# A change to a kernel

A Trainium2 kernel in Tile. Each change is traced through the code before it is run; then its result is given, and at the end why.

## The inputs

From the reference program:

~~~python
D_MODEL = 1024
BATCH = 1
SEQ = 256
DEPTH = 1
CTX_LEN = 256
GRID_W = 64
GLA_HEADS = 4
GLA_DK = 128
GLA_DV = 256
GLA_RANK = 16
GLA_TAU = 16.0
GLA_CHUNK = 64
GLA_QK = GLA_HEADS * GLA_DK
GLA_V = GLA_HEADS * GLA_DV
RET_HEADS = 4
RET_DK = 128
RET_DV = 256
RET_CHUNK = 128
RET_QK = RET_HEADS * RET_DK
RET_V = RET_HEADS * RET_DV
ROPE_BASE = 10000.0
N_GROUPS = 4
EXPERTS_PER_GROUP = 8
N_EXPERTS = N_GROUPS * EXPERTS_PER_GROUP
TOP_K = 2
EXPERT_FF = 256
MOE_BLOCK = 128
NORM_EPS = 1e-6
IN_SPLITS = (GLA_QK, GLA_QK, GLA_V, GLA_V, GLA_RANK, GLA_RANK,
             RET_QK, RET_QK, RET_V, RET_V, D_MODEL, D_MODEL)
IN_WIDTH = sum(IN_SPLITS)
HEAD_DIM = 64
ROPE_THETA = 10000.0
EPS = 1e-6
ATTN_SCALE = HEAD_DIM ** -0.5
Q_BLOCK = 128
DSA_HEADS = 8
DSA_Q_RANK = 256
DSA_KV_RANK = 128
IDX_HEADS = 8
IDX_DIM = 64
IDX_SCALE = IDX_HEADS ** -0.5 * IDX_DIM ** -0.5
DSA_TOPK_MAX = 256
NSA_HEADS = 8
NSA_KV_HEADS = 2
NSA_GROUP = NSA_HEADS // NSA_KV_HEADS
CMP_BLOCK = 32
def setup_inputs(seed=0):
    out = dict(first_inputs(seed))
    for name, value in second_inputs(seed + 1).items():
        if name != "x":
            out[name + "_2"] = value
    return out
def setup_inputs(seed=0):
    import zlib
    import numpy as np
    out = dict(_drawn_inputs(seed))
    spreads = {}
    factors = {'b_router_group': 8.0,
     'b_router_expert': 2.759,
     'norm1_g_2': 2.772,
     'dsa_cq_g_2': 3.261,
     'dsa_ckv_g_2': 8.0,
     'idx_k_ln_g_2': 3.867,
     'idx_k_ln_b_2': 4.706,
     'dsa_qn_g_2': 8.0,
     'dsa_kn_g_2': 8.0,
     'nsa_cmp_pe_2': 8.0,
     'nsa_qn_g_2': 8.0,
     'nsa_kn_g_2': 8.0,
     'norm2_g_2': 8.0,
     'mem_norm_g_2': 8.0,
     'xq_norm_g_2': 8.0,
     'xk_norm_g_2': 8.0,
     'norm3_g_2': 9.602}
    for name, (base, spread) in spreads.items():
        noise = np.random.default_rng([zlib.crc32(name.encode()), seed]).standard_normal(out[name].shape)
        drawn = base * np.exp(spread * noise) if base else spread * noise
        out[name] = __import__('jax').numpy.asarray(drawn.astype(out[name].dtype))
    for name, factor in factors.items():
        out[name] = (out[name] * factor).astype(out[name].dtype)
    return out
~~~

## The kernel

This version passes the check below. Parts that the changes do not touch are left out, as marked.

~~~python
import math
from contextlib import ExitStack, nullcontext
import numpy as np
import concourse.bass as bass
import concourse.tile as tile
from concourse import mybir
F32 = mybir.dt.float32
F32R = mybir.dt.float32r
U8 = mybir.dt.uint8
I32 = mybir.dt.int32
AF = mybir.ActivationFunctionType
ALU = mybir.AluOpType
# ... lines 13 to 15 left out
T = 256
# ... lines 17 to 19 left out
FIXED = 8
# ... lines 21 to 29 left out
        self.at, self.parts, self.n = {}, [], 0
    def add(self, name, a):
        a = np.asarray(a, dtype=np.float32).reshape(128, -1)
        self.at[name] = (self.n, a.shape[1])
# ... lines 34 to 36 left out
        return np.ascontiguousarray(np.concatenate(self.parts, axis=1))
# ... lines 38 to 89 left out
    same = np.tile(np.eye(32, dtype=np.float32), (4, 4))
# ... lines 91 to 110 left out
    for nm in ('norm1', 'norm2', 'norm3'):
# ... lines 112 to 115 left out
    for nm in ('dsa_qn_g', 'nsa_qn_g'):
# ... lines 117 to 131 left out
    slot = np.zeros((128, 2, 2, 4))
# ... lines 133 to 204 left out
    at = {'smalls': pk.at, 'mconst': mk.at, 'const2': ck.at}
# ... lines 206 to 211 left out
class Kern:
    def __init__(self, tc, I, out, at, dump=None):
        self.tc, self.nc, self.I, self.out, self.at = tc, tc.nc, I, out, at
# ... lines 215 to 224 left out
        return (pool or self.ring).tile([128, 2048], F32, tag="w", name="wt")
    def load_w(self, name, *idx, pool=None):
        t = self.wtile(pool)
        src = self.I[name]
        for i in idx:
            src = src[i]
        self.nc.sync.dma_start(out=t, in_=src)
        return t
    def split(self, src, n=1024, into=None, after=(None, None), engine=None):
        nc = self.nc
        hi, lo = into or [self.hl.tile([128, n], F32R, tag=p, name=p) for p in ("hi", "lo")]
# ... lines 236 to 240 left out
    def w_step(self, k, parts, streams, outs, off=0):
        nc = self.nc
        hi, lo = parts[k // 4]
# ... lines 244 to 251 left out
    def x_step(self, k, parts, streams, outs):
        nc = self.nc
        hi, lo = parts[k // 4]
        c = slice(k % 4 * 256, k % 4 * 256 + 256)
        for (xh, xl), ps in zip(streams, outs):
# ... lines 257 to 262 left out
    def proj_w(self, name, i, streams, tag="ps", off=0, wt=None, parts=None, lows=(None, None)):
        wt = self.load_w(name, i) if wt is None else wt
        outs = [self.bank("pw", tag) for _ in streams]
        parts = parts or []
# ... lines 267 to 271 left out
    def proj_w2(self, name, idx, stream, tags, off=0):
        wts = [self.load_w(name, i) for i in idx]
        outs = [self.bank("pw", t) for t in tags]
        parts = [[], []]
# ... lines 276 to 281 left out
    def proj_x(self, name, i, streams, tag="ps", wt=None, parts=None, lows=(None, None)):
        wt = self.load_w(name, i) if wt is None else wt
        outs = [self.bank("px", tag) for _ in streams]
        parts = parts or []
        for k in range(8):
            if k // 4 == len(parts):
                parts.append(self.split(wt[:, k * 256:(k + 4) * 256], engine=lows[k // 4]))
            self.x_step(k, parts, streams, outs)
        return outs
# ... lines 291 to 296 left out
    def parts_chunk(self, src, c, gain, hi, lo, off=0, tag=None):
        nc = self.nc
        ps = self.bank("tp", tag or "tp")
# ... lines 300 to 303 left out
        for kk in range(2):
# ... lines 305 to 308 left out
            last = nc.scalar.mul(hi[:, d, :], p, g), nc.vector.scalar_tensor_tensor(lo[:, d, :], p, g, hi[:, d, :].bitcast(F32), op0=ALU.mult, op1=ALU.subtract)
# ... lines 310 to 323 left out
    def run(self, upto=3):
        tc, nc = self.tc, self.nc
        with ExitStack() as es:
# ... lines 327 to 329 left out
            self.ring = ent(tc.tile_pool(name="ring", bufs=3))
# ... lines 331 to 340 left out
            R = dict(side="right", reuse_waits="tile")
# ... lines 342 to 364 left out
                            with tc.tile_pool(name="b2", bufs=1, **R) as P:
# ... lines 366 to 379 left out
        ps = self.bank("ada", "tp")
# ... lines 381 to 427 left out
    def mixer(self, PA, PB, PC):
        tc, nc, I = self.tc, self.nc, self.I
# ... lines 430 to 448 left out
        wada, wt = [], [self.wtile() for _ in range(3)]
# ... lines 450 to 458 left out
        wlr, same = wlrs[:, 0:256].rearrange("p (k n) -> p k n", k=8), wlrs[:, 256:384]
# ... lines 460 to 463 left out
        def normed(r, src, tag, last=None):
# ... lines 465 to 472 left out
            for t in range(2):
                last = v.tensor_scalar(xn[:, t, :], src[:, t, :], rs[:, t:t + 1], None, op0=ALU.mult).ins
            hf = tb([128, 8, 256], tag, name="hf")
# ... lines 476 to 489 left out
        last = normed(1, cx, "M1")
# ... lines 491 to 503 left out
        parts = [[], [], []]
        outs = [[self.bank(("pw", "pw", "px")[i]) for _ in range(2)] for i in range(3)]
        def chunk(c, after=None):
# ... lines 507 to 514 left out
            for r in range(2):
                hf = xT[r]
                for k in (2 * c, 2 * c + 1):
                    if r and k % 2:
                        nc.scalar.activation(hf[:, k, :], hf[:, k, :], AF.Identity, scale=sA[:, k, r:r + 1], bias=ada[:, k, r:r + 1])
                    else:
                        (nc.gpsimd if r else v).tensor_scalar(hf[:, k, :], hf[:, k, :], sA[:, k, r:r + 1], ada[:, k, r:r + 1],
                                                              op0=ALU.mult, op1=ALU.add)
                a = nc.scalar.copy(S[r][0][:, s, :], hf[:, s, :]).ins
                b = v.tensor_tensor(S[r][1][:, s, :], hf[:, s, :], S[r][0][:, s, :].bitcast(F32), op=ALU.subtract).ins
            return a, b
        def part(i, hh, after=(None, None)):
            parts[i].append(self.split(wt[i][:, hh * 1024:(hh + 1) * 1024], into=places[2 * i + hh], after=after,
                                       engine=nc.gpsimd if (i, hh) == (1, 1) else None))
        def products(c, i):
            for k in (2 * c, 2 * c + 1):
                (self.x_step if i == 2 else self.w_step)(k, parts[i], [SC, SL], outs[i])
        part(0, 0)
        last = chunk(0, self.low)
        with tc.issue_after(last[0]):
            for evac in evacs:
                evac()
        part(1, 0, last)
        products(0, 0)
        last = chunk(1)
        products(0, 1)
        products(1, 0)
        part(2, 0, last)
        part(0, 1, last)
        last = chunk(2)
# ... lines 545 to 547 left out
        part(1, 1, last)
# ... lines 549 to 556 left out
        for kk in range(2):
            for j in range(4):
                k = kk * 4 + j
                for r, hf in ((0, lhf), (1, chf)):
                    nc.tensor.matmul(lr_ps[32 * j:32 * j + 32, r * 256:(r + 1) * 256], lhsT=wlr[:, k, :],
                                     rhs=hf[:, k, :], start=kk == 0 and r == 0, stop=kk == 1 and r == 1)
# ... lines 563 to 568 left out
        nc.gpsimd.tensor_tensor(lrwx[64:128], lrw[64:128], lrwx[64:128].bitcast(F32), op=ALU.subtract)
        nc.scalar.copy(lrx, lr_all)
        for a in (32, 96):
            v.tensor_tensor(lrx[a:a + 32], lr_all[a:a + 32], lrx[a:a + 32].bitcast(F32), op=ALU.subtract)
# ... lines 573 to 588 left out
        gate = nc.gpsimd.memset(xcc[:, :, 0:1], 0.0).ins
# ... lines 590 to 593 left out
        def vproj(base, names, tags, done=None):
# ... lines 595 to 597 left out
            for c in range(4):
                pc, pl = done if done and c == 0 else self.proj_x('w1', base + c, [SC, SL], lows=(None, None) if base == 4 else (PO, None))
                nc.scalar.copy(b[:, :, c * 256:(c + 1) * 256], pc.rearrange("p (t n) -> p t n", t=2))
                v.tensor_copy(a[:, :, c * 256:(c + 1) * 256], pl.rearrange("p (t n) -> p t n", t=2))
                yield
# ... lines 603 to 622 left out
        def sums(r):
            for i in range(8):
                v.tensor_tensor_scan(xx[r][:, i, 1:257], mn[r][:, i, :], xx[r][:, i, 1:257], 0.0, op0=ALU.add, op1=ALU.subtract)
        sums(0)
        self.dump("xcl", xcl[:, :, 0:257])
        for c in range(2):
            pl, = self.proj_w('w1', 2 + c, [SL])
            late = nc.scalar.mul(QK[:, 2 * c:2 * c + 2, 0, :], pl.rearrange("p (h t) -> p h t", h=2), 128.0 ** -0.5).ins
        def gla_states():
# ... lines 632 to 634 left out
            for d in range(2):
# ... lines 636 to 647 left out
                yield
# ... lines 649 to 651 left out
            yield
        def gla_levels():
            STs, SXs, qxs = [], [], []
            for hp in range(2):
# ... lines 656 to 660 left out
                for li, w in enumerate([128] + LEVELS + [0]):
                    if w:
# ... lines 663 to 672 left out
                        sub(Ev[:, :, 0, :, w:], xFs[:, :, :, w:], mF, op=ALU.subtract)
                        sub(Ev[:, :, 0, :, :w], mB, xB0[:, :, :, :w], op=ALU.subtract)
                        sub(Ev[:, :, 1, :, :w], mF, xFs[:, :, :, :w], op=ALU.subtract)
                        sub(Ev[:, :, 1, :, w:], xB0[:, :, :, w:], mB, op=ALU.subtract)
# ... lines 677 to 694 left out
                    yield
# ... lines 696 to 698 left out
        def gla_out():
# ... lines 700 to 702 left out
            for hp in range(2):
# ... lines 704 to 708 left out
                for h in range(2):
                    v.tensor_scalar(qx[:, 1, h, :], xB[:, h, 0:256], xB[:, h, 256:257], None, op0=ALU.subtract)
# ... lines 711 to 713 left out
                for i in range(2):
# ... lines 715 to 729 left out
                    yield
            self.dump("og", og)
            st['rg'] = self.rstd(ssg.rearrange("p a b -> p (a b)"), 8, 1.0 / 256, "rsg")
        def ret():
# ... lines 734 to 746 left out
            yield
# ... lines 748 to 750 left out
            yield
            rQ, rK, rvl = st['rQ'], st['rK'], st['rvl']
            for u in (rK, rQ):
# ... lines 754 to 761 left out
                yield
# ... lines 763 to 767 left out
            for j in range(2):
# ... lines 769 to 775 left out
                yield
            orr = st['orr'] = ta([128, 2, D], "O8", name="orr")
            mv = st['mv'] = self.small.tile([128, 4, 2, 2], F32, tag="mv", name="mv", bufs=1)
            for c in range(2):
                for i in range(2):
# ... lines 781 to 796 left out
                    yield
# ... lines 798 to 800 left out
        with tc.issue_after(gate):
            nc.gpsimd.dma_start(out=self.crow, in_=I['crow'].to_broadcast([128, D]))
        for k in range(2):
            tr = tb([128, 512], "t2", name="ctr", bufs=2)
            cr = self.crow[:, k * 512:(k + 1) * 512]
            with tc.issue_after(late):
# ... lines 807 to 809 left out
        def both():
            yield from self.ada_steps(1)
            yield from self.ada_steps(2)
# ... lines 813 to 823 left out
        for c in range(2):
            pc, pl = self.proj_w('w1', 8 + c, [SC, SL])
            nc.scalar.mul(rK[:, 2 * c:2 * c + 2, :], pl.rearrange("p (h t) -> p h t", h=2), 128.0 ** -0.5)
# ... lines 827 to 829 left out
            nc.scalar.mul(rkc[:, 2 * c:2 * c + 2, :], pc.rearrange("p (h t) -> p h t", h=2), 128.0 ** -0.5)
# ... lines 831 to 843 left out
        bg = ret()
        def gates(which, base, gain, hi, lo):
# ... lines 846 to 850 left out
            for c in range(4):
                pl, = self.proj_x('w1', base + c, [SL], lows=(None, PO) if which == 'g' else (PO, None))
                pv = pl.rearrange("p (t n) -> p t n", t=2)
                pull(bg, 2 if which == "g" else 3)
# ... lines 855 to 858 left out
                yield c, sg, gn
        hi, lo = (tb([128, 8, 256], "h1" + n, F32R, name="oTg") for n in "hl")
        og = st['og']
        for c, sg, gn in gates("g", 16, None, hi, lo):
# ... lines 863 to 865 left out
            if c:
                self.parts_chunk(og, c - 1, gn, hi, lo)
        self.og_parts = (hi, lo)
        sgs = []
        srg = ta([128, 2, D], "B8", name="srg")
        for c, sg, _ in gates("r", 20, None, None, None):
            if c == 0:
                self.parts_chunk(og, 3, gn, hi, lo)
            nc.gpsimd.tensor_copy(srg[:, :, c * 256:(c + 1) * 256], sg)
        pull(bg, 99)
        hi, lo = (tb([128, 8, 256], "R" + n, F32R, name="oTr") for n in "12")
        orr, mv, rr = st['orr'], st['mv'], st['rr']
        def gated(c):
            cs = slice(c * 256, (c + 1) * 256)
            for i in range(2):
                v.tensor_scalar(orr[:, i, cs], orr[:, i, cs], mv[:, c, i, 0:1], rr[:, 2 * c + i:2 * c + i + 1], op0=ALU.subtract, op1=ALU.mult)
            v.tensor_tensor(orr[:, :, cs], orr[:, :, cs], srg[:, :, cs], op=ALU.mult)
        self.or_parts = (hi, lo)
        self.ths = []
        for which in range(2):
            th = tb([128, 8, 256], "M%d" % which, name="th")
            for c in range(4):
                pl, = self.proj_w('w1', 24 + 4 * which + c, [SL])
                nc.scalar.activation(th[:, 2 * c:2 * c + 2, :], pl.rearrange("p (b t) -> p b t", b=2), AF.Tanh, scale=0.5)
                if which == 0:
                    gated(c)
                    if c:
                        self.parts_chunk(orr, c - 1, 0.5, hi, lo)
                elif c == 0:
                    self.parts_chunk(orr, 3, 0.5, hi, lo)
# ... lines 896 to 909 left out
    def merge(self, PB, PC):
        nc, I, v, ada = self.nc, self.I, self.nc.vector, self.ada
# ... lines 912 to 921 left out
        self.early = [next(self.loads) for _ in range(2)]
# ... lines 923 to 925 left out
        for c in range(4):
# ... lines 927 to 935 left out
            v.tensor_tensor(yl[:, s, :], y, yh[:, s, :].bitcast(F32), op=ALU.subtract)
# ... lines 937 to 940 left out
        self.held = self.tc.alloc_tile_pool(name="held", bufs=1, reuse_waits="tile")
# ... lines 942 to 950 left out
        w2 = [self.load_w('w2', 8), self.load_w('w2', 9)]
        more(2)
        for c in range(4):
            po, = self.proj_x('w2', 8 + c, [(yh, yl)], wt=w2[c])
            last = self.last
            if c < 2:
                w2.append(self.load_w('w2', 10 + c))
# ... lines 958 to 964 left out
            if c > 1:
                with self.tc.issue_after(last):
# ... lines 967 to 969 left out
        with self.tc.issue_after(last):
# ... lines 971 to 976 left out
    def expert_loads(self):
        order = [('memT',), ('wxkv', 0)]
# ... lines 979 to 993 left out
        for i, o in enumerate(order):
            n = i % 15
            pool = self.ring2 if n < 8 else self.ring3 if n < 12 else self.ring
            if i < 2:
                yield self.load_w(*o, pool=pool)
# ... lines 999 to 1006 left out
            yield t
    def router_logits(self, hf):
# ... lines 1009 to 1021 left out
        def turned(c):
            self.sumsq_chunk(h, c, ss, also=c == 3)
            for kk in range(2):
# ... lines 1025 to 1028 left out
                if kk:
                    self.last_turn = v.tensor_scalar(hf[:, k, :], ps[:, 0:256], A2[:, k:k + 1], None, op0=ALU.mult).ins
                else:
                    nc.scalar.mul(hf[:, k, :], ps[:, 0:256], A2[:, k:k + 1])
        def logits(c):
            if c == 0:
                self.rt = self.bank("rt")
            for k in (2 * c, 2 * c + 1):
                for t in range(2):
                    self.last_logit = nc.tensor.matmul(self.rt[:, t * 64:t * 64 + 36], lhsT=hf[:, k, t * 128:(t + 1) * 128],
                                                       rhs=wr[:, k, :], start=k == 0 and t == 0, stop=k == 7 and t == 1).ins
        return turned, logits
    def memory_keys(self, hf, wt, tag):
# ... lines 1042 to 1049 stand in the diff
        ss = S.tile([128, 2, 4], F32, tag="ssm", name="ssm", bufs=1)
# ... lines 1051 to 1060 stand in the diff
        r2 = S.tile([128, 2], F32, tag="rsm2", name="rsm2", bufs=1)
        v.tensor_tensor(r2, r, r, op=ALU.mult)
        def post(ps):
            sq = tiles("sq", F32)
            nc.scalar.activation(sq, ps, AF.Square)
# ... lines 1066 to 1068 left out
            km = tiles("sq", F32)
            for t in range(2):
                for h in range(2):
                    cs = slice(t * 256 + h * 128, t * 256 + h * 128 + 128)
                    nc.scalar.mul(km[:, cs], ps[:, cs], f[:, t, h:h + 1])
            return km
        def turned(c, km):
# ... lines 1076 to 1079 left out
            nc.scalar.mul(self.xkT[:, 2 * c:2 * c + 2, :], pt.rearrange("p (h m) -> p h m", h=2), self.sm('xk_norm'))
        km = post(self.k0)
        yield
        pull(self.memory_keys(hf, self.load_w('wxkv', 1), "bg"), 99)
        turned(0, km)
        km = post(self.keys)
# ... lines 1086 to 1101 stand in the diff
    def onehot(self, P, pos, i64, g):
        OH = P.tile([128, 2, 256], F32R, name="OH", tag="OH")
        equal = self.nc.vector.tensor_tensor
        for t in range(2):
            if 4 * g < FIXED:
                b = [128, 4, 64]
                ins = equal(OH[:, t].rearrange("p (e s) -> p e s", e=4), pos[:, t, 4 * g:4 * g + 4].unsqueeze(2).to_broadcast(b),
# ... lines 1109 to 1115 left out
            for j in (1, 2):
                b = [128, 2, 32]
                ins = equal(o[:, :, 32 + 32 * j:64 + 32 * j], q[:, :, j:j + 1].to_broadcast(b), i64[:, None, 0:32].to_broadcast(b), op=ALU.is_equal)
        return OH, ins.ins
    def moe(self, P):
        tc, nc, I, ada, h = self.tc, self.nc, self.I, self.ada, self.h
        S, v = self.small, nc.vector
        self.ahead += [next(self.loads) for _ in range(3)]
        for i, (tag, bufs) in enumerate((("aux", 1), ("XT", 2))):
            self.ahead.insert(4 + i, P.tile([128, 2 * D], F32, name="w0", tag=tag, bufs=bufs))
            nc.sync.dma_start(out=self.ahead[4 + i], in_=I['wgu'][2 + i, 0])
        def tiles(n):
            self.ahead += [next(self.loads) for _ in range(n - len(self.ahead))]
            r, self.ahead = self.ahead[:n], self.ahead[n:]
            return r
        mr, mcol, A2, B2 = self.mr, self.mcol, self.A2, self.B2
        i64, keyrow, rankrow = mr[:, 36:100], mr[:, 100:132], mr[:, 132:164]
        def st(name, *shape):
            return S.tile([128] + list(shape), F32, tag=name, name=name, bufs=1)
# ... lines 1135 to 1141 stand in the diff
        tri, ones = (P.tile([128, 128], F32R, name=n, tag="hid", bufs=2) for n in ("tri", "ones"))
        nc.scalar.copy(tri, mcol('tri'))
        nc.scalar.copy(ones, self.ones)
        with tc.issue_after(self.last_turn):
# ... lines 1146 to 1168 left out
        chosen = v.tensor_scalar(A, Lr, -3.2e38, None, op0=ALU.is_lt).ins
        xh = P.tile([128, 2, D], F32R, name="xh", tag="xh")
        xl = P.tile([128, 2, D], F32R, name="xl", tag="xl")
        def low(c):
            cs = slice(c * 256, (c + 1) * 256)
            for t in range(2):
                v.scalar_tensor_tensor(xl[:, t, cs], h[:, t, cs], rs[:, t:t + 1], xh[:, t, cs].bitcast(F32), op0=ALU.mult, op1=ALU.subtract)
        for c in range(4):
            cs = slice(c * 256, (c + 1) * 256)
            for t in range(2):
                nc.scalar.mul(xh[:, t, cs], h[:, t, cs], rs[:, t:t + 1])
        with tc.issue_after(chosen):
            low(0)
        with tc.issue_after(self.last_logit):
            pull(keys, 9)
        ps = self.bank("pos", "tp")
        for t in range(2):
            nc.tensor.matmul(ps[:, t * 32:(t + 1) * 32], lhsT=tri, rhs=A[:, t, :], start=True, stop=t == 0)
        placed = nc.tensor.matmul(ps[:, 32:64], lhsT=ones, rhs=A[:, 0, :], start=False, stop=True).ins
# ... lines 1188 to 1190 left out
        with tc.issue_after(placed):
            pull(keys, 99)
        nc.scalar.copy(self.k0, self.keys)
        OHs = {0: self.onehot(P, pos, i64, 0)}
        with tc.issue_after(OHs[0][1]):
# ... lines 1196 to 1198 left out
        with tc.issue_after(chosen):
            v.tensor_tensor(ge, L[:, :, 0:4], gm.to_broadcast([128, 2, 4]), op=ALU.subtract)
# ... lines 1201 to 1206 left out
        v.tensor_tensor(ex, m2, m1, op=ALU.subtract)
# ... lines 1208 to 1223 left out
        def order():
# ... lines 1225 to 1256 left out
            v.tensor_tensor(Wr[:, :, 1, :], Wp, Wr[:, :, 0, :].bitcast(F32), op=ALU.subtract)
            v.tensor_tensor(cnt, cnt, cap, op=ALU.subtract)
# ... lines 1259 to 1268 left out
        def gather(g):
# ... lines 1270 to 1273 left out
            mask = smask[more].rearrange("p a (h e) -> p a h e", h=2)
            XT = P.tile([128, 8, 256], F32, name="XT", tag="XT", bufs=2)
            res = G[g] = [XT]
            for k2 in range(4):
# ... lines 1278 to 1291 left out
                if k2 % 2:
                    yield
# ... lines 1294 to 1307 left out
            v.tensor_tensor(wm.rearrange("p a (h e) -> p a h e", h=2), wv, mask, op=ALU.mult)
# ... lines 1309 to 1311 left out
            yield
        def by_turns(steps):
            last = None
            for step in steps:
                with tc.issue_after(last) if last else nullcontext():
                    last = step().ins
            return last
# ... lines 1319 to 1329 left out
        def experts(n, pr, XT, before):
            pg = self.bank("gu")
            gu(pg, pr, XT, 0, tiles(n))
            before = turn(before)
            gu(pg, pr, XT, 1, tiles(n))
# ... lines 1335 to 1342 left out
        def down(n, pr, hT, ws, yh, yl):
            wts = tiles(n)
# ... lines 1345 to 1349 left out
            for nh in range(2):
# ... lines 1351 to 1354 left out
                v.tensor_tensor(yl[:, pr, c], y, yh[:, pr, c].bitcast(F32), op=ALU.subtract)
# ... lines 1356 to 1370 left out
        wts = [tiles(2) for _ in range(3)]
# ... lines 1372 to 1374 left out
        with tc.issue_after(first):
# ... lines 1376 to 1382 left out
        last = FIXED // 2 + (32 - FIXED) // 3
        many = [2] * (FIXED // 2) + [3] * ((32 - FIXED) // 3)
        for p in range(1, last + 1):
            g, pr = divmod(p, 2)
            if p == 1:
                gu(pgs[1], 1, cur[0], 1, tiles(2))
                hT = turn(pend[0])
                hid = gated(pgs[1])
            elif p < last:
# ... lines 1392 to 1396 left out
            def ahead():
                if p < last - 1 and pr:
# ... lines 1399 to 1414 left out
        tc, nc, I, v, h = self.tc, self.nc, self.I, self.nc.vector, self.h
# ... lines 1416 to 1459 left out
    def fold(self, ss, m, n, s, s2, post, tag, later=False):
# ... lines 1461 to 1465 left out
        def last():
# ... lines 1467 to 1469 left out
        return last if later else last()
    def proj_o(self, wt, hi, lo, banks, start, stop):
        nc = self.nc
        for half in range(2):
            whi, wlo = self.split(wt[:, half * 1024:(half + 1) * 1024])
            for kk in range(2):
                k = 2 * half + kk
                w = slice(kk * 512, (kk + 1) * 512)
                for t in range(2):
                    s = slice(t * 128, (t + 1) * 128)
                    nc.tensor.matmul(banks[t], lhsT=hi[:, k, s], rhs=whi[:, w], start=start and k == 0, stop=False)
                    nc.tensor.matmul(banks[t], lhsT=hi[:, k, s], rhs=wlo[:, w], start=False, stop=False)
                    nc.tensor.matmul(banks[t], lhsT=lo[:, k, s], rhs=whi[:, w], start=False, stop=stop and k == 3)
    def second(self, P):
        nc, I, v, S, x = self.nc, self.I, self.nc.vector, self.small, self.h
        def til(shape, tag, dt=F32, name=None, bufs=1):
            return P.tile(shape, dt, tag=tag, name=name or tag, bufs=bufs)
        w3 = [self.load_w('w3', 0)]
        nfin = til([128, D], "nfin")
        nc.sync.dma_start(out=nfin, in_=I['nfin'].to_broadcast([128, D]))
        w3.append(self.load_w('w3', 1))
# ... lines 1491 to 1496 left out
        w3.append(self.load_w('w3', 2))
        wt = self.load_w('wq2')
# ... lines 1499 to 1503 left out
        hi, lo = self.fh, self.fl
        w30 = [self.split(w3[0][:, 0:1024], engine=nc.gpsimd)]
        lasts = []
        for c in range(4):
            last = self.parts_chunk(x, c, gain, hi, lo, tag=("tp", "bg")[c // 2])
            lasts.append(last)
# ... lines 1510 to 1515 left out
        with self.tc.issue_after(last[1]):
            for t in range(2):
                v.tensor_tensor(u[:, t], x[:, t], nfin, op=ALU.mult)
        with self.tc.issue_after(last[0]):
            for i, src in enumerate((x, u)):
                for t in range(2):
                    j = til([128, D], "q8", name="junk")
# ... lines 1523 to 1531 left out
        pcq, = self.proj_w('w3', 0, [(hi, lo)], wt=w3[0], parts=w30)
        ch, cl = til([128, 2, 256], "ch", F32R), til([128, 2, 256], "cl", F32R)
        for k in range(2):
            g = self.sm('cq_g')[:, k:k + 1]
            p = pcq[:, k * 256:(k + 1) * 256]
            nc.scalar.mul(ch[:, k], p, g)
            v.scalar_tensor_tensor(cl[:, k], p, g, ch[:, k].bitcast(F32), op0=ALU.mult, op1=ALU.subtract)
        sq = til(sq512, "s5", name="sq", bufs=5)
        nc.scalar.activation(sq, pcq, AF.Square)
        pm, = self.proj_x('w3', 1, [(hi, lo)], wt=w3[1], parts=w31)
        ps = self.bank("cqs", "bg")
# ... lines 1543 to 1546 left out
        scq = self.fold(ps[:, 0:2].unsqueeze(2), 1, 256, r12, q12, 1.0, "scq")
        scq = scq.rearrange("p t m -> p (t m)")
        ms = til([128, 2, 256], "ms")
        nc.scalar.copy(ms, pm.rearrange("p (t n) -> p t n", t=2))
        ckv, kix, wix, gns = ms[:, :, 0:128], ms[:, :, 128:192], ms[:, :, 192:200], ms[:, :, 200:224]
# ... lines 1552 to 1558 stand in the diff
        def qproj(w, tag):
            banks = [self.bank("pq", tag) for _ in range(2)]
            for c in range(4):
                o = banks[c // 2][:, (c % 2) * 256:(c % 2) * 256 + 256]
                s = slice(w * 512 + c * 128, w * 512 + c * 128 + 128)
# ... lines 1564 to 1569 left out
        def rope_T(ps, b, dst, cs, sn, tag):
            raw = til(sq512, "s5", name="raw", bufs=5)
            nc.scalar.copy(raw, ps)
            pr = self.bank("rot", "tp")
            nc.tensor.matmul(pr, lhsT=cc('perm'), rhs=raw, start=True, stop=True)
# ... lines 1575 to 1588 left out
        def kT(src, nm, tag):
            d = til([128, 256], "K" + nm)
# ... lines 1591 to 1595 left out
        def knorm(kv, n, nm):
# ... lines 1597 to 1602 left out
            rotate(kr, kv, (tabs[nm][:, 0], tabs[nm][:, 1]), [2, n, 64], "swk2")
# ... lines 1604 to 1607 left out
        def queries(banks, nm, s, s2):
            qT = til([128, 4, 256], "T" + nm)
            sps = self.bank("qss", "bg")
            for b in range(2):
                rope_T(banks[b], b, qT, tabs[nm][:, 0], tabs[nm][:, 1], "bg")
# ... lines 1613 to 1619 left out
            f = self.fold(sps[:, 0:16].rearrange("p (t m) -> p t m", t=2), 8, 64, s, s2, 0.125, "f" + nm, later=True)
            def factors():
                g = f()
                fp = S.tile([128, 2, 8], F32, tag="fp" + nm, name="fp", bufs=1)
# ... lines 1624 to 1626 left out
            return qT, factors
        pc, = self.proj_w('w3', 2, [(hi, lo)], wt=w3[2])
        wparts = [self.split(wt[:, k * 1024:(k + 1) * 1024]) for k in range(2)]
        rrow = til([128, 256], "s5", name="rrow", bufs=5)
        self.bcast_cols(r12, rrow, tag="bg")
        pqi = qproj(1, "ps")
        pt = self.bank("ckT", "bg")
# ... lines 1634 to 1636 left out
        nc.scalar.mul(cT, pt[:, 0:256], self.sm('ckv_g'))
# ... lines 1638 to 1658 left out
        qiT = til([128, 4, 256], "Tqi")
# ... lines 1660 to 1662 left out
        for t in range(2):
            v.tensor_scalar(kn[:, t, 0], kix[:, t], mv[:, t, 0:1], rk[:, t], op0=ALU.subtract, op1=ALU.mult)
# ... lines 1665 to 1674 left out
        for i, nm in enumerate(('kd', 'ks', 'kw')):
            tb = til([128, 2, 2, 64], "tab" + nm)
            for o in range(2):
                gr = row[:, i * 128 + o * 64:i * 128 + o * 64 + 64]
                with self.tc.issue_after(self.pow):
                    nc.gpsimd.tensor_tensor(tb[:, o], rope[:, o], gr[:, None, :].to_broadcast([128, 2, 64]), op=ALU.mult)
            tabs[nm] = tb
        tbc = til([128, 2, 64], "tabkc")
        with self.tc.issue_after(self.pow):
            nc.gpsimd.tensor_tensor(tbc, cc('ropec').rearrange("p (o d) -> p o d", o=2), row[:, 384:512].rearrange("p (o d) -> p o d", o=2), op=ALU.mult)
        for nm in ('dsa_qn_g', 'nsa_qn_g'):
            tb = til([128, 2, 256], "tab" + nm)
            for o, src in enumerate(('cosT', 'sinT')):
                nc.scalar.mul(tb[:, o], cc(src), self.sm(nm)[:, o:o + 1])
            tabs[nm] = tb
        pqd = qproj(0, "ps")
        pk = self.bank("kvd", "bg")
# ... lines 1692 to 1694 left out
        for t in range(2):
            nc.scalar.mul(kv[:, t].rearrange("p o d -> p (o d)"), pk[:, t * 128:(t + 1) * 128], skv[:, t])
# ... lines 1697 to 1700 left out
        qdT, fd = queries(pqd, 'dsa_qn_g', scq, s2c)
        kiT = kT(ki2, "ki", "ps")
        wcmp = til([128, 32, 64], "pT", name="wcmp", bufs=2)
# ... lines 1704 to 1707 left out
        Xl = til([128, 32, 2, 16], "q8", name="Xl")
# ... lines 1709 to 1713 left out
        pc = self.bank("cmp", "bg")
# ... lines 1715 to 1723 left out
        def full(i, nm):
            pb, = self.proj_x('w3', 3 + i, [(hi, lo)])
            kv2 = til([128, 2, 2, 2, 64], "kv" + nm)
            for t in range(2):
                nc.scalar.mul(kv2[:, t].rearrange("p o g d -> p (o g d)"), pb[:, t * 256:(t + 1) * 256], r12[:, t:t + 1])
            kvs.append([knorm(kv2[:, :, 0], 2, nm), kv2])
        kdT = kT(kd2, 'kd', "bg")
        full(0, 'ks')
        mem_steps(1)
# ... lines 1733 to 1735 left out
        dmask = {}
        for t in (1, 0):
# ... lines 1738 to 1742 left out
            for c0 in range(0, 4, nh):
                banks = [self.bank("ix") for _ in range(2)]
                for c in range(nh):
                    for j, ps in enumerate(banks):
                        with self.tc.issue_after(cmp_.ins):
                            nc.tensor.matmul(ps[:, c * n:(c + 1) * n], lhsT=qiT[64 * j:64 * j + 64, c0 + c, t * 128:(t + 1) * 128],
                                             rhs=kiT[64 * j:64 * j + 64, 0:n], start=True, stop=True)
                for j, ps in enumerate(banks):
                    rl = til(sq512, "s5", name="rl", bufs=5)
                    nc.scalar.activation(rl, ps, AF.Relu)
                    for c in range(nh):
                        h = 2 * (c0 + c) + j
# ... lines 1755 to 1761 left out
            big = til([128, n], "bg%d" % t, name="bg")
            with self.tc.issue_after(self.pow):
# ... lines 1764 to 1771 left out
            dm = dmask[t] = til([128, n], "dm%d" % t, F32R, name="dm")
            v.scalar_tensor_tensor(dm, ac, -1e30, cmask[:, m0], op0=ALU.add, op1=ALU.min)
        mem_steps(1)
        full(1, 'kw')
        kvs[0][0] = kT(kvs[0][0], 'ks', "bg")
# ... lines 1777 to 1787 left out
        mem_steps(1)
        pqn = []
        for c in range(2):
            p, = self.proj_w('w3', 5 + c, [(hi, lo)], tag="ps")
            pqn.append(p)
        kvs[1][0] = kT(kvs[1][0], 'kw', "bg")
        pt = self.bank("kbT", "bg")
# ... lines 1795 to 1797 left out
        pt = self.bank("vbd", "bg")
# ... lines 1799 to 1802 left out
        for t in range(2):
            nc.scalar.mul(x[:, t], u[:, t], r1[:, t:t + 1])
        self.dump("x2", x)
        cmr = til([128, 256], "cmr", F32R)
        nc.scalar.copy(cmr, cmask)
# ... lines 1808 to 1814 stand in the diff
            mx = S.tile([128, 8], F32, tag="mx", name="mx")
            sums = S.tile([128, 8], F32, tag="sums", name="sums")
            for c0 in range(0, 4, nh):
                banks = [self.bank("sc") for _ in range(2)]
                for ps in banks:
                    nc.tensor.matmul(ps.rearrange("p (c s) -> p c s", c=nh), lhsT=idr, rhs=mask[:, None, :].to_broadcast([128, nh, n]),
# ... lines 1821 to 1828 stand in the diff
                    v.scalar_tensor_tensor(mx[:, hs], mx[:, hs], -1.0, f[:, t, hs], op0=ALU.mult, op1=ALU.mult)
                    for c in range(nh):
                        h = 4 * j + c0 + c
                        nc.scalar.activation(sm[:, h], ps[:, c * n:(c + 1) * n], AF.Exp, scale=f[:, t, h:h + 1], bias=mx[:, h:h + 1],
                                             accum_out=sums[:, h:h + 1])
            v.tensor_scalar(sums, sums, 1e-30, None, op0=ALU.max)
            rc = S.tile([128, 8], F32, tag="rc", name="rc")
            v.reciprocal(rc, sums)
            if gate is not None:
                v.tensor_tensor(rc.rearrange("p (j c) -> p j c", j=2), rc.rearrange("p (j c) -> p j c", j=2),
                                gate.rearrange("p (c j) -> p j c", j=2), op=ALU.mult)
            return sm, rc, t
        def turn(sm, rc, t):
            pT = til([128, t + 1, 2, 512], "pT", name="pT", bufs=2)
            for j in range(2):
# ... lines 1844 to 1846 left out
                for s_ in range(t + 1):
                    ps = self.bank("pT", "tp")
                    for c in range(4):
                        nc.tensor.transpose(ps[:, c * 128:(c + 1) * 128], sm[:, 4 * j + c, s_ * 128:(s_ + 1) * 128], self.ident)
                    if j:
                        v.tensor_copy(pT[:, s_, j], ps)
                    else:
                        nc.scalar.copy(pT[:, s_, j], ps)
            return pT
        mh, ml = self.fh, self.fl
        def mix(po, c0, t):
            pv = po.rearrange("p (c q) -> p c q", c=4)
            s = (slice(None), slice(c0, c0 + 4), slice(t * 128, (t + 1) * 128))
            nc.scalar.copy(mh[s], pv)
            v.tensor_tensor(ml[s], pv, mh[s].bitcast(F32), op=ALU.subtract)
        nm4, n01 = cc('nmask').rearrange("p (t n) -> p t n", t=2), cc('n01').rearrange("p (t n) -> p t n", t=2)
        def compressed(t):
            ps = self.bank("cs", "bg")
# ... lines 1865 to 1873 left out
            v.tensor_tensor(pcm, pcm, mx.unsqueeze(2).to_broadcast(bc), op=ALU.subtract)
# ... lines 1875 to 1883 left out
            pt = self.bank("pcT", "bg")
# ... lines 1885 to 1889 left out
        def nsa(t, b):
            if not late:
                late.append(fn())
            sm = scores(qnT, kvs[b][0], t, cmr[:, 128 - 128 * t:256], late[0], gt[:, t, :, 1 + b])
            yield
            if b == 0:
                pcT = compressed(t)
            pT = turn(*sm)
            if b == 0:
                pos[t] = self.bank("on", "bg")
                for c in range(4):
                    nc.tensor.matmul(pos[t][:, c * 128:(c + 1) * 128], lhsT=vb[:, c, :], rhs=pcT, start=c == 0, stop=False)
            for s_ in range(t + 1):
                for j in range(2):
                    nc.tensor.matmul(pos[t][64 * j:64 * j + 64, :], lhsT=kvs[b][1][:, s_, 1, j, :], rhs=pT[:, s_, j],
                                     start=False, stop=b == 1 and s_ == t)
            if b == 1:
# ... lines 1907 to 1913 stand in the diff
            for s_ in range(t + 1):
                for j in range(2):
                    nc.tensor.matmul(po[64 * j:64 * j + 64, :], lhsT=vd[:, s_, :], rhs=pT[:, s_, j], start=s_ == 0, stop=s_ == t)
            mix(po, 0, t)
            yield
# ... lines 1919 to 1925 left out
        for nh in range(2):
            self.proj_o(self.load_w('wo2', 1, nh), mh[:, 0:4], ml[:, 0:4], acc[nh], True, False)
# ... lines 1928 to 1933 left out
            for c in (2 * nh, 2 * nh + 1):
                self.parts_chunk(x, c, gain, fh, fl, off)
                self.sumsq_chunk(x, c, ss)
        for nh in range(2):
# ... lines 1938 to 1948 stand in the diff
            pn = pns[c]
            nc.scalar.mul(xqT[:, 2 * c:2 * c + 2], pn.rearrange("p (h t) -> p h t", h=2), self.sm('xq_norm'))
            sq = til(sq512, "s5", name="sq", bufs=5)
            nc.scalar.activation(sq, pn, AF.Square)
            for hh in range(2):
                for t in range(2):
                    o = t * 4 + 2 * c + hh
# ... lines 1956 to 1962 stand in the diff
            sums = S.tile([128, 4], F32, tag="sums4", name="sums4")
            for c in range(2):
                ps = self.bank("xs")
                for j in range(2):
                    h = 2 * c + j
                    nc.tensor.matmul(ps[:, j * 256:(j + 1) * 256], lhsT=xqT[:, h, t * 128:(t + 1) * 128], rhs=self.xkT[:, h, :],
                                     start=True, stop=True)
                hs = slice(2 * c, 2 * c + 2)
                v.tensor_reduce(mx[:, hs], ps.rearrange("p (j s) -> p j s", j=2), op=ALU.max, axis=AX.X)
                v.scalar_tensor_tensor(mx[:, hs], mx[:, hs], -1.0, fx[:, t, hs], op0=ALU.mult, op1=ALU.mult)
                for j in range(2):
                    h = 2 * c + j
# ... lines 1975 to 1983 stand in the diff
            for h in range(4):
                v.tensor_scalar(sm[:, h], sm[:, h], rc[:, h:h + 1], None, op0=ALU.mult)
            pT = til([128, 2, 512], "pT", name="xpT", bufs=2)
            for m in range(2):
# ... lines 1988 to 1990 left out
                (nc.scalar.copy if m else v.tensor_copy)(pT[:, m], ps)
            po = self.bank("xo", "bg")
            for h in range(4):
                for m in range(2):
                    nc.tensor.matmul(po[:, h * 128:(h + 1) * 128], lhsT=self.xv[:, m, h * 128:(h + 1) * 128],
                                     rhs=pT[:, m, h * 128:(h + 1) * 128], start=m == 0, stop=m == 1)
            pv, s = po.rearrange("p (h q) -> p h q", h=4), slice(t * 128, (t + 1) * 128)
            nc.scalar.copy(oh[:, :, s], pv)
            v.tensor_tensor(ol[:, :, s], pv, oh[:, :, s].bitcast(F32), op=ALU.subtract)
        self.s4 = S.tile([128, 2, 4], F32, tag="s4", name="s4", bufs=1)
        for nh in range(2):
            po = [self.bank("xo2") for _ in range(2)]
            self.proj_o(self.load_w('wxo', nh), oh, ol, po, True, True)
            add_rows(nh, po, self.sm('norm3'), self.s4, 0)
        self.dump("x4", x)
    def mlp(self, P):
        nc, I, v, x = self.nc, self.I, self.nc.vector, self.h
        def til(shape, tag, dt=F32, name=None, bufs=1):
            return P.tile(shape, dt, tag=tag, name=name or tag, bufs=bufs)
        acc = [[self.bank("acc") for _ in range(2)] for _ in range(2)]
        def first(c, pi=None):
# ... lines 2012 to 2020 left out
            v.tensor_tensor(rlo, rl, rh.bitcast(F32), op=ALU.subtract)
            return rh, rlo
        def second(c, rh, rlo):
            wt = self.load_w('wfo', c)
            for k in range(2):
                whi, wlo = self.split(wt[:, k * 1024:(k + 1) * 1024])
                for t in range(2):
                    s = slice(t * 128, (t + 1) * 128)
                    for nh in range(2):
                        w = slice(nh * 512, (nh + 1) * 512)
                        a = acc[t][nh]
                        last = c == 15 and k == 1
                        nc.tensor.matmul(a, lhsT=rh[:, k, s], rhs=whi[:, w], start=c == 0 and k == 0, stop=False)
                        nc.tensor.matmul(a, lhsT=rh[:, k, s], rhs=wlo[:, w], start=False, stop=False)
                        nc.tensor.matmul(a, lhsT=rlo[:, k, s], rhs=whi[:, w], start=False, stop=last)
        ahead = [first(c, p) for c, p in enumerate(self.proj_w2('wfi', (0, 1), (self.fh, self.fl), ("bg", "bg")))]
# ... lines 2037 to 2048 left out
def kernel(**inputs):
    import concourse.bacc as bacc
    from concourse.bass_utils import run_bass_kernel_spmd
    arrays, at = prepare(inputs)
# ... lines 2053 to 2059 left out
~~~

## The check

Each version is built for the chip and then run in the instruction-level simulator with its race detector on. The run must end, and the outputs must be finite and agree with the reference within bounds. A version can fail by a data race, a semaphore race, a deadlock, NaN or inf, wrong values, a read of memory that it has not written, or a refusal by the build. The simulator fills memory that was never written with NaN and refuses most reads of bytes that still belong to an earlier tile. Tile gives a tile its slot at its first write; tiles of one tag take their slots in the order in which the code first writes them, while other ready work may be reordered; a deadlock over slots is found when the kernel is built. The race detector takes semaphore waits and drains, with what follows from them, as order. Queue order serves between TensorE's matmuls and transposes, except in the row-tile case below; on another engine it does not order a compute instruction's write after an earlier compute instruction's read, whatever the distance. It also counts as data races, when nothing orders them, two engines on one PSUM bank and 32-partition quadrant, reads included; two matmuls from different row tiles of one tiling mode into one bank and quadrant; and two Pool instructions in which different Q7 cores both read or both write the same 16 partitions, the cores being counted from each operand's start partition. A wait on an engine's compute instruction covers its earlier compute instructions. Most reads of SBUF or PSUM bytes last written under another tensor's name are refused, padding included.

## Change 1, to the kernel above

~~~diff
--- before.py
+++ after.py
@@ -1042,8 +1042,8 @@
         ps = self.keys = self.bank("kvm", tag)
         for t in range(2):
             for k in range(8):
-                self.nc.tensor.matmul(ps[:, t * 256:(t + 1) * 256], lhsT=hf[:, k, t * 128:(t + 1) * 128],
-                                      rhs=wt[:, k * 256:(k + 1) * 256], start=k == 0, stop=k == 7)
+                self.kvm = self.nc.tensor.matmul(ps[:, t * 256:(t + 1) * 256], lhsT=hf[k // 4][:, k % 4, t * 128:(t + 1) * 128],
+                                                 rhs=wt[:, k * 256:(k + 1) * 256], start=k == 0, stop=k == 7).ins
                 yield
     def memory_kv(self, tiles):
         nc, I, S, v = self.nc, self.I, self.small, self.nc.vector
@@ -1051,10 +1051,10 @@
         mem = self.wtile().rearrange("p (t d) -> p t d", t=2)
         nc.sync.dma_start(out=mem, in_=I['mem'].rearrange("(t p) d -> p t d", p=128))
         raw, g = self.load_w('memT').rearrange("p (k t) -> p k t", k=8), self.sm('mem_norm')
-        hf = tiles("memT", F32)
+        hf = tiles("hf", F32)
         for c in range(4):
             for k in (2 * c, 2 * c + 1):
-                nc.scalar.mul(hf[:, k, :], raw[:, k, :], g[:, k:k + 1])
+                nc.scalar.mul(hf[k // 4][:, k % 4, :], raw[:, k, :], g[:, k:k + 1])
             self.sumsq_chunk(mem, c, ss)
         yield
         r = self.rstd_rows(ss, "rsm")
@@ -1086,16 +1086,11 @@
         yield
         turned(1, km)
         yield
-        raw = self.load_w('memT').rearrange("p (k t) -> p k t", k=8)
-        hi, lo = parts = tiles("memh", F32R), tiles("meml", F32R)
-        for k in range(8):
-            nc.scalar.mul(hi[:, k, :], raw[:, k, :], g[:, k:k + 1])
-            v.scalar_tensor_tensor(lo[:, k, :], raw[:, k, :], g[:, k:k + 1], hi[:, k, :].bitcast(F32), op0=ALU.mult, op1=ALU.subtract)
-        yield
         for c in range(2):
-            ps, = self.proj_x('wxkv', 2 + c, [parts], tag="bg")
-            for t in range(2):
-                nc.scalar.mul(self.xv[:, t, c * 256:(c + 1) * 256], ps[:, t * 256:(t + 1) * 256], r[:, t:t + 1])
+            yield from self.memory_keys(hf, self.load_w('wxkv', 2 + c), "bg")
+            ps = self.keys
+            nc.scalar.mul(self.xv[:, 0, c * 256:(c + 1) * 256], ps[:, 0:256], r[:, 0:1])
+            v.tensor_scalar(self.xv[:, 1, c * 256:(c + 1) * 256], ps[:, 256:512], r[:, 1:2], None, op0=ALU.mult)
             yield
         self.dump("xkT", self.xkT)
         self.dump("xv", self.xv)
@@ -1135,7 +1130,7 @@
         raw, g = self.early[0].rearrange("p (k t) -> p k t", k=8), self.sm('mem_norm')
         for k in range(8):
             nc.scalar.mul(raw[:, k, :], raw[:, k, :], g[:, k:k + 1])
-        keys = self.memory_keys(raw, self.early[1], "ps")
+        keys = self.memory_keys([raw[:, 0:4], raw[:, 4:8]], self.early[1], "ps")
         gtop, etop = st("gtop", 2, 8), st("etop", 2, 8)
         for a in (gtop, etop):
             v.memset(a, 3.0e38)
@@ -1552,7 +1547,7 @@
         self.xv = til([128, 2, 512], "xv")
         self.xkT = til([128, 4, 256], "xkT")
         mkv = self.memory_kv(lambda nm, dt: til([128, 512], "s5", dt, name=nm, bufs=5) if nm == "sq" else
-                             til([128, 8, 256], "pT", dt, name=nm, bufs=2))
+                             [til([128, 4, 256], tag, dt, name=nm) for tag in ("q8", "Tqi")])
         def mem_steps(n):
             for _ in range(n):
                 next(mkv, 0)
@@ -1808,7 +1803,7 @@
         mem_steps(1)
         fd = fd()
         late = []
-        def scores(qT, kT_, t, mask, f, gate):
+        def scores(qT, kT_, t, mask, f, gate, between=0):
             n = 128 * (t + 1)
             nh = 512 // n
             sm = til([128, 8, n], "sm", name="sm", bufs=2)
@@ -1821,8 +1816,10 @@
                                      start=True, stop=False)
                 for c in range(nh):
                     for j, ps in enumerate(banks):
-                        nc.tensor.matmul(ps[:, c * n:(c + 1) * n], lhsT=qT[64 * j:64 * j + 64, c0 + c, t * 128:(t + 1) * 128],
-                                         rhs=kT_[64 * j:64 * j + 64, 0:n], start=False, stop=c == nh - 1)
+                        last = nc.tensor.matmul(ps[:, c * n:(c + 1) * n], lhsT=qT[64 * j:64 * j + 64, c0 + c, t * 128:(t + 1) * 128],
+                                                rhs=kT_[64 * j:64 * j + 64, 0:n], start=False, stop=c == nh - 1).ins
+                with self.tc.issue_after(last):
+                    mem_steps(between)
                 for j, ps in enumerate(banks):
                     hs = slice(4 * j + c0, 4 * j + c0 + nh)
                     v.tensor_reduce(mx[:, hs], ps.rearrange("p (c s) -> p c s", c=nh), op=ALU.max, axis=AX.X)
@@ -1907,7 +1904,7 @@
                 mix(pos[t], 4, t)
             yield
         def dsa(t):
-            sm = scores(qdT, kdT, t, dmask[t], fd, None)
+            sm = scores(qdT, kdT, t, dmask[t], fd, None, 6 if t else 5)
             yield
             pT = turn(*sm)
             po = self.bank("od", "bg")
@@ -1938,11 +1935,10 @@
             self.proj_o(self.load_w('wo2', 0, nh), mh[:, 4:8], ml[:, 4:8], acc[nh], False, True)
             add_rows(nh, acc[nh], self.sm('norm2'), s3, 0)
         self.dump("x3", x)
-        mem_steps(1)
         rx = self.rstd_rows(s3, "rx")
         rx2 = S.tile([128, 2], F32, tag="rx2", name="rx2", bufs=1)
         v.tensor_tensor(rx2, rx, rx, op=ALU.mult)
-        xqT = til([128, 4, 256], "Tqi", name="xqT")
+        xqT = til([128, 4, 256], "Tdsa_qn_g", name="xqT")
         sps = self.bank("xss", "bg")
         pns = self.proj_w2('wxq', (0, 1), (fh, fl), ("ps", "ps"))
         for c in range(2):
@@ -1956,7 +1952,6 @@
                     nc.tensor.matmul(sps[:, o:o + 1], lhsT=sq[:, hh * 256 + t * 128:hh * 256 + t * 128 + 128], rhs=self.ones[:, 0:1],
                                      start=True, stop=True)
         fx = self.fold(sps[:, 0:8].rearrange("p (t m) -> p t m", t=2), 4, 128, rx, rx2, 128.0 ** -0.5, "fx")
-        oh, ol = til([128, 4, 256], "Tdsa_qn_g", F32R, name="oh"), til([128, 4, 256], "Tnsa_qn_g", F32R, name="ol")
         def xscores(t):
             sm = til([128, 4, 256], "sm", name="xsm", bufs=2)
             mx = S.tile([128, 4], F32, tag="mx4", name="mx4")
@@ -1975,9 +1970,9 @@
                     nc.scalar.activation(sm[:, h], ps[:, j * 256:(j + 1) * 256], AF.Exp, scale=fx[:, t, h:h + 1],
                                          bias=mx[:, h:h + 1], accum_out=sums[:, h:h + 1])
             return sm, sums
-        mem_steps(1)
         parts = [xscores(t) for t in range(2)]
-        mem_steps(1)
+        mem_steps(99)
+        oh, ol = til([128, 4, 256], "Tdsa_qn_g", F32R, name="oh"), til([128, 4, 256], "Tnsa_qn_g", F32R, name="ol")
         for t, (sm, sums) in enumerate(parts):
             rc = S.tile([128, 4], F32, tag="rc4", name="rc4")
             v.reciprocal(rc, sums)
~~~

### Trace

1. Inventory, in diff order.
 - `memory_keys`: `hf` becomes a pair of [128,4,256] halves, indexed `hf[k // 4][:, k % 4, ...]`; `self.kvm` stores the last instruction.
 - `memory_kv`: `hf` comes from `tiles("hf", F32)`. The second reading of `memT`, its hi/lo split and the `proj_x` calls go. xv now comes from `memory_keys` with bank "kvm", tag "bg", and t=1 is evacuated on VectorE.
 - `moe`: passes two slices of `raw`.
 - `tiles` lambda: hf goes into tags "q8" and "Tqi" instead of "pT".
 - `scores`: new `between`, with mem steps under `issue_after(last)`; `dsa` passes 6 or 5.
 - Tail: two single mem steps go, one becomes `mem_steps(99)`; xqT moves to "Tdsa_qn_g"; the `oh, ol` calls move down.

2. Shapes of the halves. For k=0 the operand is `hf[0][:, 0, t*128:...]`; k=3 gives `hf[0][:, 3]`; k=4 gives `hf[1][:, 0]`; k=7 gives `hf[1][:, 3]`. The writers in `memory_kv` use the same indices, `nc.scalar.mul(hf[k // 4][:, k % 4, :], raw[:, k, :], ...)`, for all eight k. In `moe`, `raw[:, 0:4]` and `raw[:, 4:8]` cover the same eight chunks. The call `pull(self.memory_keys(hf, self.load_w('wxkv', 1), "bg"), 99)` receives the list too. Every byte read has a writer under the right name.

3. Is the new xv the same number? Old: (memT·g) split into hi and lo, times `wxkv[2+c]`, then times r. New: the same product in plain F32, stationary `hf` [128,128], moving `wt` [128,256], out [128,256] at `t*256`. The `proj_x` result was read at `ps[:, t * 256:(t + 1) * 256]` with weight columns of 256 per k, so the layout agrees. `self.xv[:, 0, ...]` takes columns 0:256 with `r[:, 0:1]`, and `self.xv[:, 1, ...]` takes 256:512 with `r[:, 1:2]`. Both groups lie in one 2 KiB bank: t=1's start clears the bits of t=0, but t=0 is finished by then, and the Trainium skill's PSUM page says the clear touches bits, not data. Values hold.

4. The two evacuations read one bank from ScalarE and VectorE. Unsynchronised, that would be a bank conflict. Tile keeps two engines on one bank in order with a semaphore, and the two reads are ordinary traced instructions. One PSUM input and one pointer scalar are legal on VectorE.

5. Step counting of the generator. Steps 1 to 4 (hf; k0; second keys; `turned(1, km)`) are met by the four printed `mem_steps(1)` before `scores`. The old version had three more, matching its old steps 5, 6 and 7, so the count is consistent. Now each c takes 16 yields from `memory_keys` plus one after evacuation, 17 steps. In `dsa(0)`, n=128, nh=4, one c0 trip: 5 steps. In `dsa(1)`, n=256, nh=2, two trips: 12 steps. Sum 17: the 17th call leaves `memory_keys`, evacuates and yields. `mem_steps(99)` then runs c=1 and ends; further `next(mkv, 0)` return 0. Reading of xv by the "xo" matmuls comes after `mem_steps(99)`, so xv is fully written by then.

6. Tag "Tqi", bufs=1. qiT is written before the first mem step, while its readers, the "ix" matmuls, stand after `mem_steps(1)` that writes hf[1]. Is this a deadlock? hf[1] needs qiT released, so its muls wait for matmuls coded later. Those matmuls use "ix" banks, kiT and an edge to `cmp_`. The printed tiles of that phase ("s5" rl, "bg%d", "dm%d") have no earlier-coded tile that depends on hf[1]: the "s5" tiles of mem step 2 stand after the dmask loop. Step 1 takes two "w" slots of the ring (`mem`, `raw`), yet no weight load lies between it and the index matmuls in the printed code. Other ready work passes the stalled muls. The "bg" bank of keys c=1 is opened in step 3, coded after the loop. No cycle appears.

7. Tag "q8", bufs=1. Printed users are `junk` and `Xl`, both first written before step 1; Xl's readers belong to the compression, coded before. After hf[0], no printed line takes "q8". Parts of `compressed` and `add_rows` are on left-out lines; a "q8" tile there would wait for hf[0], whose last reader is at `mem_steps(99)`. The printed lines do not show one.

8. Tag "Tdsa_qn_g": qdT, then xqT, then oh. qdT's last reader is `dsa` scores; xqT is written after x3 and read by both `xscores`. oh is first written in the following loop, after `parts = [...]`. xqT's readers need only "xs" banks and "sm" slots (two, for two t), none depending on oh. "Tqi" being held by hf until the end no longer matters to xqT. Sizes are all 4 KiB per partition, and "pT" keeps its maximum from `turn`, so space does not grow.

9. PSUM tag "bg" while kvm stays open from the first dsa to the second. "od", "on", "cs" and "pcT" share the tag, and `proj_w2` in `mlp` with ("bg","bg") shows at least two slots. Can kvm starve? It ends inside the second `dsa`'s scores, before that dsa's "od"; those matmuls need "sc" banks and an "sm" slot, no "bg". "cs" and "pcT" follow each other and free their bank before "on". With two slots one stays free for them. The order of the dsa and nsa generators is left out, so the tightest case cannot be drawn, but no cycle is forced.

10. `issue_after(last)` puts the mem matmuls behind the score matmuls on TensorE only; the wxkv load on sync and the evacuations get no edge. `last` is a local of `scores`, set in every trip since nh is 2 or 4. The mem matmuls use K=128 into their own bank, away from the 64-row score tiles.

11. Removed block. The `memT` reload and "memh"/"meml" tiles had no other reader. `r` and `g` were already used as late in the old version. Removing `mem_steps(1)` after x3 loses no producer, since `mem_steps(99)` completes the generator before the first read of xv. The "w" ring meets wxkv 2 in the dsa phase, then wo2, wxq, wxkv 3, wxo, each released by matmuls coded before the next need.

12. Weighing. Values, names, shapes and step counts hold. The riskiest new access is hf in "Tqi", written while qiT is still to be read; it is closed by the index loop depending on nothing after it. The remaining doubt is a slot cycle through "q8" or "bg" on unseen lines. The forecast is that the version passes.

Verdict before the run: it passes the check (chance of passing: 76 in 100).

### Result

The version passed the check. It also gave the right result on a Trainium2 chip.

## Why change 1 passed

A near version deadlocked:

~~~text
DeadlockException: Deadlock detected!
Tile xqT_8825 (needed by I-8945, InstActivation from kernel.py::1946) is waiting for a slot of tag 'Tqi' of pool 'b2' (bufs=1); all of that tag's slots are held by hf_7655.
Tile hi_9168 (needed by I-9170, InstTensorCopy from kernel.py::237) is waiting for a slot of tag 'hi' (without tag= or offset=, a tile's tag is its name) of pool 'hl2' (bufs=3); all of that tag's slots are held by hi_9088, hi_9104, hi_9152.
Tile wt_9222 (needed by I-9223, InstDMACopy from kernel.py::231) is waiting for a slot of tag 'w' of pool 'ring' (bufs=3); all of that tag's slots are held by wt_9002, wt_9150, wt_9220.
[cut]
~~~

From that version to this one:

~~~diff
--- before.py
+++ after.py
@@ -1939,5 +1939,5 @@
         rx2 = S.tile([128, 2], F32, tag="rx2", name="rx2", bufs=1)
         v.tensor_tensor(rx2, rx, rx, op=ALU.mult)
-        xqT = til([128, 4, 256], "Tqi", name="xqT")
+        xqT = til([128, 4, 256], "Tdsa_qn_g", name="xqT")
         sps = self.bank("xss", "bg")
         pns = self.proj_w2('wxq', (0, 1), (fh, fl), ("ps", "ps"))
@@ -1953,5 +1953,4 @@
                                      start=True, stop=True)
         fx = self.fold(sps[:, 0:8].rearrange("p (t m) -> p t m", t=2), 4, 128, rx, rx2, 128.0 ** -0.5, "fx")
-        oh, ol = til([128, 4, 256], "Tdsa_qn_g", F32R, name="oh"), til([128, 4, 256], "Tnsa_qn_g", F32R, name="ol")
         def xscores(t):
             sm = til([128, 4, 256], "sm", name="xsm", bufs=2)
@@ -1974,4 +1973,5 @@
         parts = [xscores(t) for t in range(2)]
         mem_steps(99)
+        oh, ol = til([128, 4, 256], "Tdsa_qn_g", F32R, name="oh"), til([128, 4, 256], "Tnsa_qn_g", F32R, name="ol")
         for t, (sm, sums) in enumerate(parts):
             rc = S.tile([128, 4], F32, tag="rc4", name="rc4")
~~~

The place most likely to break was xqT. `hf` now keeps the one "Tqi" slot until `mem_steps(99)`, which is coded after `parts = [xscores(t) for t in range(2)]`, and those calls read xqT.

The near version wrote xqT into "Tqi". Its message names the pair: xqT_8825 waits for the slot held by hf_7655. The scores need xqT, while the remaining readers of hf, the `memory_keys` matmuls for `wxkv` 3, are coded after them. Why those matmuls could not go ahead of the scores is not shown, since the message is cut. The waits for "hi" and "w" slots are likely consequences; wt_9002 is likely the `wxkv` 3 tile, still unread.

Here `xqT = til([128, 4, 256], "Tdsa_qn_g", name="xqT")` takes the slot of qdT, whose readers, the `dsa` scores, are coded before it and need nothing of xqT. No printed line asks for "Tqi" after hf. `oh` follows xqT in that tag, and its first write comes after both `xscores`. Moving only the `til` call for `oh` was not run; a slot is given at first write.

The rule is Tile's slot rule, with bufs=1 taken from the code and the wait of xqT for hf's slot from the message.

The trace in hindsight. The forecast was right. Step 8 decided it: xqT follows qdT in "Tdsa_qn_g", so hf holding "Tqi" "no longer matters to xqT". Step 12 named a different hf risk, the write after qiT; the pass settles that for the build.

Step 11 is false in "each released by matmuls": wo2 and wxo tiles are read in `proj_o` by `self.split(wt[...])`, so those copies release them. Only the two wxkv tiles are printed as direct matmul operands.

The count in step 5 holds: 16 yields and one more make 17, and 5 + 2 × 6 = 17.

Steps 7 and 9 rested partly on left-out lines ("q8" users, the order of the `dsa` and `nsa` generators); the pass settles that neither forms a cycle.

To carry over. When a change parks a long-lived tile in a bufs=1 tag, list each later tile of that tag and check that the parked tile's last reader does not depend (by data, a slot or slot order, say) on work that needs the later tile.
